# A change to a kernel

A Trainium2 kernel in Tile. Each change is traced through the code before it is run; then its result is given, and at the end why.

## The inputs

From the reference program:

~~~python
D_MODEL = 1024
BATCH = 1
SEQ = 512
DEPTH = 1
SB_HEADS = 8
SB_HEAD_DIM = 64
SB_WIDTH = SB_HEADS * SB_HEAD_DIM
SB_BLOCK = 128
GDN_HEADS = 4
GDN_HEAD_DIM = 128
GDN_WIDTH = GDN_HEADS * GDN_HEAD_DIM
GDN_CHUNK = 64
CONV_K = 4
EPS = 1e-6
SPLIT_SIZES = (3 * SB_WIDTH, SB_WIDTH, 3 * GDN_WIDTH, GDN_WIDTH, GDN_HEADS, GDN_HEADS, D_MODEL, D_MODEL)
N_IN = 3 * SB_WIDTH + SB_WIDTH + 3 * GDN_WIDTH + GDN_WIDTH + 2 * GDN_HEADS + 2 * D_MODEL
DIFF_HEADS = 4
DIFF_HEAD_DIM = 64
DIFF_WIDTH = DIFF_HEADS * 2 * DIFF_HEAD_DIM
FOX_HEADS = 8
FOX_HEAD_DIM = 64
FOX_WIDTH = FOX_HEADS * FOX_HEAD_DIM
MIX_WIDTH = DIFF_WIDTH + FOX_WIDTH
IN_COLS = 3 * DIFF_WIDTH + 3 * FOX_WIDTH + FOX_HEADS
D_FF = 4 * D_MODEL
N_BUCKETS = 32
MAX_DISTANCE = 128
Q_BLOCK = 128
NEG = -1e30
_drawn_inputs = setup_inputs
def setup_inputs(seed=0):
    out = dict(first_inputs(seed))
    for name, value in second_inputs(seed + 1).items():
        if name != "x":
            out[name + "_2"] = value
    return out
def setup_inputs(seed=0):
    import zlib
    import numpy as np
    out = dict(_drawn_inputs(seed))
    spreads = {}
    factors = {'b_f_2': 39.216, 'lam_q1_2': 26.158, 'lam_k1_2': 2.782, 'lam_q2_2': 8.0, 'lam_k2_2': 8.0}
    for name, (base, spread) in spreads.items():
        noise = np.random.default_rng([zlib.crc32(name.encode()), seed]).standard_normal(out[name].shape)
        drawn = base * np.exp(spread * noise) if base else spread * noise
        out[name] = __import__('jax').numpy.asarray(drawn.astype(out[name].dtype))
    for name, factor in factors.items():
        out[name] = (out[name] * factor).astype(out[name].dtype)
    return out
~~~

## The kernel

This version passes the check below. Parts that the changes do not touch are left out, as marked.

~~~python
import math
from contextlib import ExitStack
import concourse.bass as bass
import concourse.tile as tile
from concourse import mybir
from concourse._compat import with_exitstack
F32 = mybir.dt.float32
F32R = mybir.dt.float32r
AF = mybir.ActivationFunctionType
ALU = mybir.AluOpType
P = 128
S = 512
D = 1024
NT = S // P
KD = D // P
# ... lines 16 to 18 left out
HD = 64
HG = 4
HF = 4
N_BUCKETS = 32
# ... lines 23 to 25 left out
class Net:
# ... lines 27 to 46 stand in the diff
        c = lambda n, shape, dt=F32: cp.tile(list(shape), dt, tag=n, name=n)
# ... lines 48 to 65 left out
        nc.vector.tensor_copy(self.ones_r, self.ones)
# ... lines 67 to 73 stand in the diff
        nc.gpsimd.memset(self.eps, EPS)
# ... lines 75 to 97 left out
    def bcast_row(self, ap, n, tag, bufs=1):
        t = self.t(self.cp, [P, n], F32, tag, bufs)
        self.nc.sync.dma_start(out=t, in_=ap.unsqueeze(0).to_broadcast([P, n]))
        return t
    def load_w(self, src, r0, c0, n=256, extra=None, nk=4):
        nc = self.nc
        ne = extra[1] if extra else 0
        rows = slice(r0, r0 + nk * P)
        raw = self.t(self.wp, [P, nk, n + ne], F32, "raw", 3)
        nc.sync.dma_start(
            out=raw[:, :, :n], in_=src[rows, c0:c0 + n].rearrange("(k p) n -> p k n", p=P)
        )
        if extra:
            nc.sync.dma_start(
                out=raw[:, :, n:],
                in_=src[rows, extra[0]:extra[0] + ne].rearrange("(k p) n -> p k n", p=P),
            )
        hi = self.t(self.wp, [P, nk, n + ne], F32R, "whi", 2)
        lo = self.t(self.wp, [P, nk, n + ne], F32R, "wlo", 2)
        nc.scalar.copy(hi, raw)
# ... lines 118 to 124 stand in the diff
        for i, (lh, ll, rh, rl) in enumerate(pairs):
# ... lines 126 to 138 stand in the diff
        ps = self.bank("mm")
# ... lines 140 to 147 stand in the diff
        nc = self.nc
        if scale is None:
            nc.scalar.copy(hi, ps)
            nc.vector.tensor_sub(lo, ps, hi.bitcast(F32))
        else:
            nc.scalar.activation(hi, ps, AF.Copy, scale=scale)
            nc.vector.scalar_tensor_tensor(
                out=lo, in0=ps, scalar=scale, in1=hi.bitcast(F32), op0=ALU.mult, op1=ALU.subtract
            )
    def sigmoid(self, s, x):
        nc = self.nc
        nc.scalar.activation(s, x, AF.Abs)
        nc.scalar.activation(s, s, AF.Exp, scale=-1.0)
# ... lines 161 to 168 stand in the diff
        nc = self.nc
        l = self.small(n)
        nc.scalar.activation(l, ss, AF.Ln, bias=self.eps, scale=1.0 / d)
# ... lines 172 to 178 stand in the diff
        nc.scalar.activation(h, x, AF.Square, accum_out=ss)
# ... lines 180 to 186 stand in the diff
            o = (slice(None), slice(4 * g, 4 * g + 4), slice(t * P, (t + 1) * P))
            self.split_ps(hT[0][o], hT[1][o], ps.rearrange("p (k n) -> p k n", k=4))
    def block1(self):
        nc, tc, a = self.nc, self.tc, self.a
        with ExitStack() as ctx:
# ... lines 192 to 201 stand in the diff
        w_in = a["w_in"][0]
        hT = self.hT
# ... lines 204 to 210 stand in the diff
        dt = self.bcast_row(a["dt_bias"][0], HG, "dt")
        self.gnw = self.bcast_row(a["gdn_norm_w"][0], GD, "gnw")
        self.gate = self.t(lp, [P, NT, S], F32, "s8")
# ... lines 214 to 234 left out
        nc.scalar.activation(l, l, AF.Ln, bias=1.0)
# ... lines 236 to 249 left out
        for which in "kqv":
            c0, ct0, f = dst[which]
            for u in range(2):
                w = self.load_cols(w_in, c0 + 256 * u)
                for j in range(2):
# ... lines 255 to 261 left out
                    acc = f(h)
                    nc.scalar.activation(acc, ps, AF.Copy, scale=tap(3))
                    for i in range(3):
                        nc.vector.scalar_tensor_tensor(
                            out=acc, in0=xp[:, i:i + S], scalar=tap(i), in1=acc,
# ... lines 267 to 286 stand in the diff
                    else:
                        nc.scalar.activation(r, r, AF.Exp, scale=-0.5, bias=self.lnqs)
                    nc.vector.tensor_mul(src, src, r)
    def g_chain(self):
        nc, tc, a, lp = self.nc, self.tc, self.a, self.lp
        N = NT * HG
# ... lines 293 to 299 stand in the diff
        ed = self.t(lp, [P, 3 * N], F32, "ed")
        nc.scalar.activation(ed, ps[:, :3 * N], AF.Exp)
        eg, er, et = ed[:, :N], ed[:, N:2 * N], ed[:, 2 * N:]
        be = self.t(lp, [P, N], F32, "be")
# ... lines 304 to 306 left out
        vb = self.t(lp, [P, NT, HG, P], F32, "s4")
# ... lines 308 to 314 stand in the diff
        M = self.t(lp, [P, NT, HG, P], F32, "s1")
        pitch = P * P + P
# ... lines 317 to 335 stand in the diff
                fill=0.0, base=0, channel_multiplier=1,
            )
            nc.gpsimd.tensor_tensor(out=v4(dec), in0=v4(dec), in1=bcol(self.beta, c), op=ALU.mult)
            nc.gpsimd.affine_select(
                out=v4(decT), in_=v4(decT), pattern=[[0, HG], [1, P]], compare_op=ALU.is_ge,
# ... lines 341 to 347 stand in the diff
                    nc.tensor.matmul(
                        pv[:, e], self.kq[:, h, 0, ck], self.kq[:, h, :, ck], start=True, stop=True
                    )
                hh = slice(2 * hp, 2 * hp + 2)
                nc.vector.tensor_tensor(out=M[:, c, hh], in0=pv[:, :, 0], in1=v4(dec)[:, hh], op=ALU.mult)
                nc.vector.tensor_tensor(out=intra[:, c, hh], in0=pv[:, :, 1], in1=v4(decT)[:, hh], op=ALU.mult)
# ... lines 354 to 360 stand in the diff
            nc.vector.tensor_tensor(out=kdec[:, c], in0=v4(ps), in1=bcol(er, c), op=ALU.mult)
        B = 16
        mb = self.t(lp, [P, B, B], F32, "mb")
        md_ap = md
        src = bass.AP(tensor=md_ap.tensor, offset=md_ap.offset, ap=[[B * P + B, P], [P, B], [1, B]])
# ... lines 366 to 388 left out
            in_=xd.rearrange("(n b) (r j) -> (b r) n j", b=8, j=P),
# ... lines 390 to 410 stand in the diff
                    out=E[:, c], in0=v4(pe), scalar=-1.0, in1=E[:, c], op0=ALU.mult, op1=ALU.add
                )
                nc.vector.scalar_tensor_tensor(
                    out=Dm[:, c], in0=v4(pd), scalar=-1.0, in1=Dm[:, c], op0=ALU.mult, op1=ALU.add
# ... lines 415 to 428 stand in the diff
            nc.scalar.activation(E[:H, c, :, H:], pv, AF.Copy, scale=-1.0)
        on = self.t(lp, [P, NT, HG, P], F32, "s6")
        st = None
        for c in range(NT):
# ... lines 433 to 468 stand in the diff
            if c:
                nc.vector.tensor_add(o, po, oi)
            else:
# ... lines 472 to 478 stand in the diff
            r = self.rstd(ss, HG, GD)
            nc.vector.tensor_tensor(
# ... lines 481 to 510 stand in the diff
            for t in range(NT):
                ps = self.proj_a(w, t, hT, 256)
# ... lines 513 to 548 stand in the diff
            nc.vector.scalar_tensor_tensor(
                out=l[:, :n], in0=z[:, :n], scalar=0.0, in1=l[:, :n], op0=ALU.max, op1=ALU.add
            )
            for kb, o, w in grp:
                m = (kb + 1) * P - q0(kb)
                nc.gpsimd.affine_select(
# ... lines 555 to 567 stand in the diff
            grp = self.SBG[gi]
            z = zs[gi]
            n = sum(w for _, _, w in grp)
            for kb, o, w in grp:
                for j in range(kb, NT):
                    gj, oj, wj = off[j]
                    lhs = self.ntri_r if j == kb else self.nones_r
                    oo = o + q0(j) - q0(kb)
                    for part in sps[gj]:
                        nc.tensor.matmul(
# ... lines 578 to 584 stand in the diff
                nc.gpsimd.affine_select(
# ... lines 586 to 593 stand in the diff
            for kb, o, w in grp:
                for vi, part in ((0, hi), (0, lo), (1, hi)):
                    nmm += 1
                    nc.tensor.matmul(
# ... lines 598 to 607 stand in the diff
        self.sgd = self.t(self.dp, [2, KD // 2, P, 2, S], F32, "sgd")
        for u in range(4):
            for which, c0 in enumerate((4104, 5128)):
# ... lines 611 to 617 stand in the diff
        nc, a, lp = self.nc, self.a, self.lp
# ... lines 619 to 639 left out
        pw = self.bcast_row(a["post_norm_w"][0], D, "nw")
# ... lines 641 to 649 stand in the diff
        ss = self.small(NT * 4, "ss", 2)
        for u in range(4):
            wu = self.load_cols(w, 256 * u)
            for t in range(NT):
                ps = self.bank("mm")
# ... lines 655 to 661 stand in the diff
                nc.vector.tensor_mul(y(t)[:, c], ps[:, :256], pw[:, c])
        for t in range(NT):
            s1 = self.small(1)
            nc.vector.tensor_reduce(out=s1, in_=ss[:, 4 * t:4 * t + 4], axis=mybir.AxisListType.X, op=ALU.add)
            r = self.rstd(s1, 1, D)
            x = self.x[:, t]
            nc.vector.scalar_tensor_tensor(out=x, in0=y(t), scalar=r, in1=x, op0=ALU.mult, op1=ALU.add)
    def block2(self):
        nc, tc, a = self.nc, self.tc, self.a
# ... lines 671 to 677 stand in the diff
                self.norm_T(self.x[:, t], wb, self.hT, t)
            self.tables2()
            self.attn2()
    def new_hT(self):
# ... lines 682 to 693 stand in the diff
        nc.vector.tensor_reduce(out=le, in_=pv, axis=mybir.AxisListType.X, op=ALU.add)
# ... lines 695 to 698 left out
        self.sg = self.t(lp, [P, 1], F32, "sg")
# ... lines 700 to 702 left out
        nc.vector.tensor_scalar(self.mean_r, self.ones, 1.0 / (2 * HD), None, ALU.mult)
        NB = N_BUCKETS
# ... lines 705 to 711 stand in the diff
        nc.sync.dma_start(out=oh, in_=a["onehot"])
        self.bias = self.t(lp, [P, HF, S], F32, "bias")
# ... lines 714 to 720 stand in the diff
# ... lines 721 to 725 left out
    def attn2(self):
        nc, a, lp = self.nc, self.a, self.lp
        w_in = a["w_in_2"][0]
        hT = self.hT
        def values(c0, extra=None):
            v = self.t(lp, [P, 2, NT, S], F32R, "v", 2)
            ex = None
            if extra:
                ex = self.t(lp, [P, NT, extra[1]], F32, "fl")
            for u in range(2):
                w = self.load_cols(w_in, c0 + 256 * u, extra=extra if u == 0 else None)
                n = 256 + (extra[1] if extra and u == 0 else 0)
                for t in range(NT):
                    ps = self.proj_a(w, t, hT, n)
                    c = slice(u * 256, (u + 1) * 256)
                    self.split_ps(v[:, 0, t, c], v[:, 1, t, c], ps[:, :256])
# ... lines 742 to 798 stand in the diff
        )
        nc.scalar.activation(s[:, :n], s[:, :n], AF.Exp, bias=m, scale=-1.0, accum_out=s1)
# ... lines 801 to 807 stand in the diff
# ... lines 808 to 811 left out
    def weighted(self, po, v, vc, hf):
        nc = self.nc
        a = self.aT[hf]
        nk = 2 * hf + 2
        for kb in range(nk):
            for x, (vi, ai) in enumerate(((0, 0), (0, 1), (1, 0))):
                nc.tensor.matmul(
                    po[:, 2 * P * hf:2 * P * (hf + 1)], v[:, vi, kb, vc], a[:, ai, kb],
# ... lines 820 to 826 stand in the diff
            n = (i + 1) * P
            sums = self.small(2)
# ... lines 829 to 836 left out
            nc.vector.scalar_tensor_tensor(
                out=p[0][:, :n], in0=p[0][:, :n], scalar=r[:, 0:1], in1=p[1][:, :n],
                op0=ALU.mult, op1=ALU.add,
            )
# ... lines 841 to 857 stand in the diff
        nc.scalar.copy(mixd[:, 0, h], r)
        nc.vector.tensor_sub(mixd[:, 1, h], r, mixd[:, 0, h].bitcast(F32))
    def fox_cum(self, fl):
        nc, a, lp = self.nc, self.a, self.lp
        F = 2 * HF
# ... lines 863 to 867 left out
        l = self.small(N, "fz", 4)
        nc.vector.scalar_tensor_tensor(out=l, in0=y, scalar=-1.0, in1=y, op0=ALU.mult, op1=ALU.min)
# ... lines 870 to 876 stand in the diff
# ... lines 877 to 880 left out
# ... lines 881 to 890 stand in the diff
    def fox_head(self, pr, e, qk, fv, mixf):
# ... lines 892 to 903 stand in the diff
                out=d, in_=d, pattern=[[-1, P]], compare_op=ALU.is_ge, fill=NEG, base=0, channel_multiplier=1
            )
            ps = self.scores(qk, pe, i)
            s1 = self.small(1)
            p = self.softmax(ps, fb[:, :n], n, s1)
            r = self.small(1)
            nc.vector.reciprocal(r, s1)
            nc.vector.tensor_scalar(p[:, :n], p[:, :n], r, None, ALU.mult)
# ... lines 912 to 918 stand in the diff
        nc, tc, a = self.nc, self.tc, self.a
        w_up, w_down = a["w_up_2"][0], a["w_down_2"][0]
        KF = w_up.shape[1] // P
# ... lines 922 to 933 stand in the diff
                bank = [None, None]
# ... lines 935 to 938 left out
                for j in range(2):
# ... lines 940 to 943 left out
                    us.append(ut)
            y0 = self.t(lp, [P, NT, S], F32, "y0")
# ... lines 946 to 960 stand in the diff
# ... lines 961 to 963 left out
                        else:
                            pend.append(step)
# ... lines 966 to 974 stand in the diff
                    s1 = self.small(1)
# ... lines 976 to 984 left out
        k, uh, ul, wh, wl = step
# ... lines 986 to 989 left out
    def build(self, upto=2):
        tc, ctx, nc, a = self.tc, self.ctx, self.nc, self.a
        self.cp = ctx.enter_context(tc.tile_pool(name="const", bufs=1))
# ... lines 993 to 1009 stand in the diff
# ... lines 1010 to 1017 left out
    half = N_BUCKETS // 2
# ... lines 1019 to 1047 left out
    shape = arrays["x"].shape
# ... lines 1049 to 1053 left out
~~~

## The check

Each version is built for the chip and then run in the instruction-level simulator with its race detector on. The run must end, and the outputs must be finite and agree with the reference within bounds. A version can fail by a data race, a semaphore race, a deadlock, NaN or inf, wrong values, a read of memory that it has not written, or a refusal by the build. The simulator fills memory that was never written with NaN and refuses most reads of bytes that still belong to an earlier tile. Tile gives a tile its slot at its first write; tiles of one tag take their slots in the order in which the code first writes them, while other ready work may be reordered; a deadlock over slots is found when the kernel is built. The race detector takes semaphore waits and drains, with what follows from them, as order. Queue order serves between TensorE's matmuls and transposes, except in the row-tile case below; on another engine it does not order a compute instruction's write after an earlier compute instruction's read, whatever the distance. It also counts as data races, when nothing orders them, two engines on one PSUM bank and 32-partition quadrant, reads included; two matmuls from different row tiles of one tiling mode into one bank and quadrant; and two Pool instructions in which different Q7 cores both read or both write the same 16 partitions, the cores being counted from each operand's start partition. A wait on an engine's compute instruction covers its earlier compute instructions. Most reads of SBUF or PSUM bytes last written under another tensor's name are refused, padding included.

## Change 1, to the kernel above

~~~diff
--- before.py
+++ after.py
@@ -27,20 +27,22 @@
     def __init__(self, ctx, tc, a, out):
         self.ctx, self.tc, self.nc, self.a, self.out = ctx, tc, tc.nc, a, out
         self.n = 0
-        self.bufs = {"tmp": 5, "tr": 4, "sgt": 2}
     def nm(self, s):
         self.n += 1
         return f"{s}_{self.n}"
     def t(self, pool, shape, dt, tag, bufs=1):
         return pool.tile(list(shape), dt, tag=tag, bufs=bufs, name=self.nm(tag))
-    def tmp(self, n=S, dt=F32, tag=None):
-        if tag is None:
-            tag = "tmp" if dt == F32 else "tr"
+    def tmp(self, tag, n=S, dt=F32):
         return self.t(self.tp, [P, n], dt, tag, self.bufs.get(tag, 1))
-    def small(self, n, tag="sm", bufs=8):
+    def small(self, n, tag="sm", bufs=16):
         return self.t(self.tp, [P, n], F32, tag, bufs)
     def bank(self, tag):
-        return self.t(self.ps, [P, S], F32, tag, {"mm": 2, "b": 6}[tag])
+        return self.t(self.ps, [P, S], F32, tag, self.banks[tag])
+    def psum(self, ctx, **banks):
+        self.banks = banks
+        self.ps = ctx.enter_context(
+            self.tc.tile_pool(name=self.nm("ps"), bufs=1, space=bass.MemoryType.PSUM)
+        )
     def consts(self):
         nc, a = self.nc, self.a
         cp = self.cp
@@ -67,7 +69,7 @@
         self.nones_r = c("nones_r", [P, P], F32R)
         nc.vector.tensor_scalar(self.nones_r, self.ones, -1.0, None, ALU.mult)
         self.ntri_r = c("ntri_r", [P, P], F32R)
-        tr = self.tmp(P)
+        tr = c("tr", [P, P])
         nc.vector.tensor_add(tr, self.gt, self.ident)
         nc.vector.tensor_scalar(self.ntri_r, tr, -1.0, None, ALU.mult)
         self.eps = c("eps", [P, 1])
@@ -118,7 +120,8 @@
         nc.vector.tensor_sub(lo, raw, hi.bitcast(F32))
         return hi, lo
     def load_cols(self, src, c0, rows=D, n=256, extra=None):
-        return [self.load_w(src, r0, c0, n, extra) for r0 in range(0, rows, 512)]
+        nk = 1024 // n
+        return [self.load_w(src, r0, c0, n, extra, nk) for r0 in range(0, rows, nk * P)]
     def mm3(self, ps, pairs, first=True):
         nc = self.nc
         n = len(pairs)
@@ -126,13 +129,19 @@
             nc.tensor.matmul(ps, lh, rh, start=(first and i == 0), stop=False, skip_group_check=not first)
             nc.tensor.matmul(ps, lh, rl, start=False, stop=False, skip_group_check=not first)
             nc.tensor.matmul(ps, ll, rh, start=False, stop=(i == n - 1), skip_group_check=not first)
+    @staticmethod
+    def ktiles(w):
+        b = 0
+        for wh, wl in w:
+            yield b, wh, wl
+            b += wh.shape[1]
     def proj_b(self, w, j, rhs, n0=0, n1=S, ps=None):
         ps = self.bank("mm") if ps is None else ps
         rh, rl = rhs
         c = slice(j * P, (j + 1) * P)
         self.mm3(ps[:, n0:n1], [
-            (w[k // 4][0][:, k % 4, c], w[k // 4][1][:, k % 4, c], rh[:, k, n0:n1], rl[:, k, n0:n1])
-            for k in range(4 * len(w))
+            (wh[:, k, c], wl[:, k, c], rh[:, b + k, n0:n1], rl[:, b + k, n0:n1])
+            for b, wh, wl in self.ktiles(w) for k in range(wh.shape[1])
         ])
         return ps
     def proj_a(self, w, t, lhs, n):
@@ -140,8 +149,8 @@
         lh, ll = lhs
         c = slice(t * P, (t + 1) * P)
         self.mm3(ps[:, :n], [
-            (lh[:, k, c], ll[:, k, c], w[k // 4][0][:, k % 4, :n], w[k // 4][1][:, k % 4, :n])
-            for k in range(4 * len(w))
+            (lh[:, b + k, c], ll[:, b + k, c], wh[:, k, :n], wl[:, k, :n])
+            for b, wh, wl in self.ktiles(w) for k in range(wh.shape[1])
         ])
         return ps
     def split_ps(self, hi, lo, ps, scale=None):
@@ -161,8 +170,8 @@
         nc.scalar.activation(s, s, AF.Ln, bias=1.0)
         nc.vector.scalar_tensor_tensor(out=s, in0=x, scalar=0.0, in1=s, op0=ALU.min, op1=ALU.subtract)
         nc.scalar.activation(s, s, AF.Exp)
-    def silu(self, x):
-        s = self.tmp()
+    def silu(self, x, tag):
+        s = self.tmp(tag)
         self.sigmoid(s, x)
         self.nc.vector.tensor_mul(x, x, s)
     def rstd(self, ss, n, d):
@@ -172,7 +181,7 @@
         r = self.small(n)
         nc.scalar.activation(r, l, AF.Exp, scale=-0.5)
         return r
-    def norm_T(self, x, wb, hT, t):
+    def norm_T(self, x, wb, hT, t, bank="t"):
         nc = self.nc
         h = self.t(self.wp, [P, D], F32, "h", 2)
         ss = self.small(1)
@@ -180,7 +189,7 @@
         r = self.rstd(ss, 1, D)
         nc.vector.scalar_tensor_tensor(out=h, in0=x, scalar=r, in1=wb, op0=ALU.mult, op1=ALU.mult)
         for g in range(2):
-            ps = self.bank("b")
+            ps = self.bank(bank)
             for j in range(4):
                 f = (4 * g + j) * P
                 nc.tensor.transpose(ps[:, j * P:(j + 1) * P], h[:, f:f + P], self.ident)
@@ -192,10 +201,16 @@
             lp = ctx.enter_context(tc.tile_pool(name="l1", bufs=1))
             self.lp = lp
             self.tp = ctx.enter_context(tc.tile_pool(name="l1t", bufs=1))
+            self.psum(ctx, mm=2, t=2, z=3, o=1)
+            self.bufs = {"g": 4, "l": 2, "av": 2, "ah": 2, "al": 2, "gsb": 2, "sgt": 1}
+            wb = self.bcast_row(a["pre_norm_w"][0], D, "nw")
+            self.new_hT()
+            for t in range(NT):
+                self.norm_T(self.x[:, t], wb, self.hT, t)
             self.g_proj()
             self.g_chain()
+            self.merges()
             self.sb()
-            self.merges()
             self.tail1()
     def g_proj(self):
         nc, a, lp = self.nc, self.a, self.lp
@@ -204,7 +219,7 @@
         cw = self.t(lp, [48, P], F32, "cw")
         nc.scalar.dma_start(out=cw, in_=a["conv_w"][0].rearrange("i (c p) -> (i c) p", p=P))
         self.taps = self.t(lp, [P, 48], F32, "taps")
-        ps = self.bank("b")
+        ps = self.bank("t")
         nc.tensor.transpose(ps[:, :48], cw, self.ident[:48, :48])
         nc.vector.tensor_copy(self.taps, ps[:, :48])
         al = self.bcast_row(a["a_log"][0], HG, "al")
@@ -267,20 +282,20 @@
                             op0=ALU.mult, op1=ALU.add,
                         )
             for h in range(HG):
-                self.silu(f(h))
+                self.silu(f(h), "g")
             if which != "v":
                 for h in range(HG):
                     src = f(h)
-                    sq = self.tmp()
+                    sq = self.tmp("g")
                     nc.scalar.activation(sq, src, AF.Square)
-                    hi = self.tmp(dt=F32R)
-                    lo = self.tmp(dt=F32R)
+                    hi = self.tmp("ah", dt=F32R)
+                    lo = self.tmp("al", dt=F32R)
                     nc.gpsimd.tensor_scalar(hi, sq, 1.0, 0.0, ALU.mult, ALU.add)
                     nc.vector.tensor_sub(lo, sq, hi.bitcast(F32))
-                    ps = self.bank("b")
+                    ps = self.bank("t")
                     nc.tensor.matmul(ps, self.ones_r, hi, start=True, stop=False)
                     nc.tensor.matmul(ps, self.ones_r, lo, start=False, stop=True)
-                    r = self.tmp()
+                    r = self.tmp("g")
                     nc.scalar.activation(r, ps, AF.Ln, bias=self.eps)
                     if which == "k":
                         nc.scalar.activation(r, r, AF.Exp, scale=-0.5)
@@ -293,7 +308,7 @@
         v4 = lambda ap: ap.rearrange("p (h d) -> p h d", h=HG)
         bcol = lambda t, c: t[:, c * HG:(c + 1) * HG].unsqueeze(2).to_broadcast([P, HG, P])
         bmask = lambda m: m.unsqueeze(1).to_broadcast([P, HG, P])
-        ps = self.bank("b")
+        ps = self.bank("t")
         nc.tensor.matmul(ps[:, 0:N], self.le, self.g, start=True, stop=True)
         nc.tensor.matmul(ps[:, N:2 * N], self.gt, self.g, start=True, stop=True)
         nc.tensor.matmul(ps[:, 2 * N:3 * N], self.ones, self.g, start=True, stop=True)
@@ -308,7 +323,7 @@
         intra = self.t(lp, [P, NT, HG, P], F32, "s5")
         for c in range(NT):
             ck = slice(c * P, (c + 1) * P)
-            ps = self.bank("b")
+            ps = self.bank("t")
             for h in range(HG):
                 nc.tensor.transpose(ps[:, h * P:(h + 1) * P], self.vT[:, h, ck], self.ident)
             nc.vector.tensor_tensor(out=vb[:, c], in0=v4(ps), in1=bcol(self.beta, c), op=ALU.mult)
@@ -317,19 +332,19 @@
         md = self.t(self.dp, [N, pitch], F32, "md")
         for c in range(NT):
             ck = slice(c * P, (c + 1) * P)
-            gs = self.tmp()
+            gs = self.tmp("g")
             nc.gpsimd.tensor_tensor(
                 out=v4(gs), in0=bmask(self.gt), in1=bcol(self.g, c), op=ALU.mult
             )
-            ps = self.bank("b")
+            ps = self.bank("t")
             nc.tensor.matmul(ps, self.le, gs, start=True, stop=True)
-            dec = self.tmp()
+            dec = self.tmp("g")
             nc.scalar.activation(dec, ps, AF.Exp)
-            ps = self.bank("b")
+            ps = self.bank("t")
             for h in range(HG):
                 hs = slice(h * P, (h + 1) * P)
                 nc.tensor.matmul(ps[:, hs], gs[:, hs], self.le, start=True, stop=True)
-            decT = self.tmp()
+            decT = self.tmp("g")
             nc.scalar.activation(decT, ps, AF.Exp)
             nc.gpsimd.affine_select(
                 out=v4(dec), in_=v4(dec), pattern=[[0, HG], [-1, P]], compare_op=ALU.is_gt,
@@ -341,7 +356,7 @@
                 fill=0.0, base=0, channel_multiplier=-1,
             )
             for hp in range(2):
-                ps = self.bank("b")
+                ps = self.bank("t")
                 pv = ps.rearrange("p (h w d) -> p h w d", h=2, w=2)
                 for e in range(2):
                     h = 2 * hp + e
@@ -354,7 +369,7 @@
             nc.sync.dma_start(
                 out=md[c * HG:(c + 1) * HG, 0:P * P].rearrange("h (i j) -> i h j", j=P), in_=M[:, c]
             )
-            ps = self.bank("b")
+            ps = self.bank("t")
             for h in range(HG):
                 nc.tensor.transpose(ps[:, h * P:(h + 1) * P], self.kq[:, h, 0, ck], self.ident)
             nc.vector.tensor_tensor(out=kbe[:, c], in0=v4(ps), in1=bcol(be, c), op=ALU.mult)
@@ -390,21 +405,21 @@
         )
         E = self.t(lp, [P, NT, HG, P], F32, "s7")
         for c in range(NT):
-            ps = self.bank("b")
+            ps = self.bank("t")
             for h in range(HG):
                 nc.tensor.transpose(ps[:, h * P:(h + 1) * P], Dm[:, c, h], self.ident)
             nc.scalar.copy(E[:, c], v4(ps))
         for s in (16, 32):
             for c in range(NT):
-                ps = self.bank("b")
+                ps = self.bank("t")
                 for h in range(HG):
                     nc.tensor.matmul(ps[:, h * P:(h + 1) * P], M[:, c, h], E[:, c, h], start=True, stop=True)
-                um = self.tmp()
+                um = self.tmp("g")
                 nc.vector.tensor_tensor(out=v4(um), in0=v4(ps), in1=bmask(self.pair[s]), op=ALU.mult)
-                pe = self.bank("b")
+                pe = self.bank("t")
                 for h in range(HG):
                     nc.tensor.matmul(pe[:, h * P:(h + 1) * P], Dm[:, c, h], um[:, h * P:(h + 1) * P], start=True, stop=True)
-                pd = self.bank("b")
+                pd = self.bank("t")
                 for h in range(HG):
                     nc.tensor.matmul(pd[:, h * P:(h + 1) * P], um[:, h * P:(h + 1) * P], Dm[:, c, h], start=True, stop=True)
                 nc.vector.scalar_tensor_tensor(
@@ -415,14 +430,14 @@
                 )
         H = P // 2
         for c in range(NT):
-            ps = self.bank("b")
+            ps = self.bank("t")
             pv = ps[:H, :HG * H].rearrange("p (h d) -> p h d", h=HG)
             for h in range(HG):
                 nc.tensor.matmul(pv[:, h], M[H:, c, h, :H], E[H:, c, h, H:], start=True, stop=True)
-            um = self.tmp()
+            um = self.tmp("g")
             uv = um[:H, :HG * H].rearrange("p (h d) -> p h d", h=HG)
             nc.scalar.copy(uv, pv)
-            ps = self.bank("b")
+            ps = self.bank("t")
             pv = ps[:H, :HG * H].rearrange("p (h d) -> p h d", h=HG)
             for h in range(HG):
                 nc.tensor.matmul(pv[:, h], Dm[:H, c, h, :H], uv[:, h], start=True, stop=True)
@@ -433,36 +448,36 @@
             ck = slice(c * P, (c + 1) * P)
             hs = [slice(h * P, (h + 1) * P) for h in range(HG)]
             if c:
-                ps = self.bank("b")
+                ps = self.bank("t")
                 for h in range(HG):
                     nc.tensor.matmul(ps[:, hs[h]], kbe[:, c, h], E[:, c, h], start=True, stop=True)
-                nwT = self.tmp()
+                nwT = self.tmp("g")
                 nc.scalar.activation(nwT, ps, AF.Copy, scale=-1.0)
-            pv = self.bank("b")
+            pv = self.bank("t")
             for h in range(HG):
                 nc.tensor.matmul(pv[:, hs[h]], E[:, c, h], vb[:, c, h], start=True, stop=(c == 0))
                 if c:
                     nc.tensor.matmul(pv[:, hs[h]], nwT[:, hs[h]], st[:, hs[h]], start=False, stop=True)
-            vn = self.tmp()
+            vn = self.tmp("g")
             nc.scalar.copy(vn, pv)
             if c:
-                po = self.bank("b")
+                po = self.bank("o")
                 for h in range(HG):
                     nc.tensor.matmul(po[:, hs[h]], self.kq[:, h, 1, ck], st[:, hs[h]], start=True, stop=True)
-                oi = self.tmp()
+                oi = self.tmp("g")
                 nc.vector.tensor_tensor(out=v4(oi), in0=v4(po), in1=bcol(eg, c), op=ALU.mult)
             if c < NT - 1:
-                pst = self.bank("b")
+                pst = self.bank("t")
                 for h in range(HG):
                     nc.tensor.matmul(pst[:, hs[h]], kdec[:, c, h], vn[:, hs[h]], start=True, stop=True)
                 ns = self.t(self.wp, [P, S], F32, "h", 2)
                 if c:
-                    sd = self.tmp()
+                    sd = self.tmp("g")
                     nc.vector.tensor_tensor(out=v4(sd), in0=v4(st), in1=bcol(et, c), op=ALU.mult)
                     nc.vector.tensor_add(ns, pst, sd)
                 else:
                     nc.vector.tensor_copy(ns, pst)
-            po = self.bank("b")
+            po = self.bank("o")
             for h in range(HG):
                 nc.tensor.matmul(po[:, hs[h]], intra[:, c, h], vn[:, hs[h]], start=True, stop=True)
             o = on[:, c].rearrange("p h d -> p (h d)")
@@ -472,7 +487,7 @@
                 nc.vector.tensor_copy(o, po)
             if c < NT - 1:
                 st = ns
-            sq = self.tmp()
+            sq = self.tmp("g")
             nc.gpsimd.tensor_tensor(out=sq, in0=o, in1=o, op=ALU.mult)
             ss = self.small(HG)
             nc.vector.tensor_reduce(out=ss, in_=v4(sq), axis=mybir.AxisListType.X, op=ALU.add)
@@ -481,30 +496,30 @@
                 out=on[:, c], in0=on[:, c], in1=r.unsqueeze(2).to_broadcast([P, HG, P]), op=ALU.mult
             )
         for c in range(NT):
-            self.silu(self.gate[:, c])
+            self.silu(self.gate[:, c], "g")
         self.oT = (self.t(lp, [P, HG, S], F32R, "s7"), self.t(lp, [P, HG, S], F32R, "s1"))
         for c in range(NT):
             o = on[:, c]
             gw = self.gate[:, c].rearrange("p (h d) -> p h d", h=HG)
             nc.gpsimd.tensor_tensor(out=gw, in0=gw, in1=bmask(self.gnw), op=ALU.mult)
             nc.vector.tensor_mul(o, o, gw)
-            ps = self.bank("b")
+            ps = self.bank("t")
             for h in range(HG):
                 nc.tensor.transpose(ps[:, h * P:(h + 1) * P], o[:, h], self.ident)
             ck = slice(c * P, (c + 1) * P)
             self.split_ps(self.oT[0][:, :, ck], self.oT[1][:, :, ck], v4(ps))
+    def qk_tile(self, pool, tag, bufs, w_in, cq, ck):
+        qk = self.t(pool, [P, 4, S], F32R, tag, bufs)
+        for i, (c0, scale) in enumerate(((ck, None), (cq, HD ** -0.5))):
+            w = self.load_cols(w_in, c0, n=P)
+            ps = self.proj_b(w, 0, self.hT)
+            b = 2 * (1 - i)
+            self.split_ps(qk[:, b], qk[:, b + 1], ps, scale)
+        return qk
     def sb(self):
         nc, a, lp = self.nc, self.a, self.lp
         w_in = a["w_in"][0]
         hT = self.hT
-        self.gsb = self.t(lp, [P, HG, S], F32, "s9")
-        for u in range(2):
-            w = self.load_cols(w_in, 1536 + 256 * u)
-            for j in range(2):
-                ps = self.proj_b(w, j, hT)
-                nc.vector.tensor_copy(self.gsb[:, 2 * u + j], ps)
-        for c in range(HG):
-            self.silu(self.gsb[:, c])
         v = self.t(self.big, [P, 2, NT, S], F32R, "xr")
         for u in range(2):
             w = self.load_cols(w_in, 1024 + 256 * u)
@@ -513,36 +528,36 @@
                 c = slice(u * 256, (u + 1) * 256)
                 self.split_ps(v[:, 0, t, c], v[:, 1, t, c], ps[:, :256])
         self.osb = (self.t(lp, [P, HG, S], F32R, "s5"), self.t(lp, [P, HG, S], F32R, "s8"))
-        for u in range(2):
-            qk = [self.t(lp, [P, 4, S], F32R, f"s{3 + j}") for j in range(2)]
-            for i, c0 in enumerate((512, 0)):
-                w = self.load_cols(w_in, c0 + 256 * u)
-                for j in range(2):
-                    ps = self.proj_b(w, j, hT)
-                    b = 2 * (1 - i)
-                    if i == 0:
-                        self.split_ps(qk[j][:, 2], qk[j][:, 3], ps)
-                    else:
-                        self.split_ps(qk[j][:, 0], qk[j][:, 1], ps, scale=HD ** -0.5)
-            for j in range(2):
-                for e in range(2):
-                    self.sb_head(2 * u + j, e, qk[j], v)
+        def prep(p):
+            qk = self.qk_tile(lp, f"s{3 + p % 2}", 1, w_in, P * p, 512 + P * p)
+            w = self.load_cols(w_in, 1536 + P * p, n=P)
+            ps = self.proj_b(w, 0, hT)
+            g = self.tmp("gsb")
+            self.sigmoid(g, ps)
+            nc.vector.tensor_mul(g, g, ps)
+            return qk, g
+        pairs = [prep(0), prep(1)]
+        for p in range(HG):
+            for e in range(2):
+                self.sb_head(p, e, *pairs[p], v)
+            if p + 2 < HG:
+                pairs.append(prep(p + 2))
     SBG = (((3, 0, 256), (2, 256, 256)), ((1, 0, 384),), ((0, 0, 512),))
-    def sb_head(self, p, e, qk, v):
+    def sb_head(self, p, e, qk, gate, v):
         nc, lp = self.nc, self.lp
         pe = slice(e * HD, (e + 1) * HD)
         q0 = lambda kb: min(kb, 2) * P
         off = {}
         zs, sps = [], []
         for gi, grp in enumerate(self.SBG):
-            z = self.bank("b")
+            z = self.bank("z")
             n = sum(w for _, _, w in grp)
             for kb, o, w in grp:
                 off[kb] = (gi, o, w)
                 kc = slice(kb * P, (kb + 1) * P)
                 qc = slice(q0(kb), S)
                 self.mm3(z[:, o:o + w], [(qk[pe, 2, kc], qk[pe, 3, kc], qk[pe, 0, qc], qk[pe, 1, qc])], first=(o == 0))
-            l = self.tmp()
+            l = self.tmp("l")
             nc.scalar.activation(l[:, :n], z[:, :n], AF.Abs)
             nc.scalar.activation(l[:, :n], l[:, :n], AF.Exp, scale=-1.0)
             nc.scalar.activation(l[:, :n], l[:, :n], AF.Ln, bias=1.0)
@@ -555,13 +570,13 @@
                     out=l[:, o:o + m], in_=l[:, o:o + m], pattern=[[1, m]], compare_op=ALU.is_gt,
                     fill=0.0, base=q0(kb) - kb * P, channel_multiplier=-1,
                 )
-            hi = self.tmp(n, F32R, tag=f"sph{gi}")
-            lo = self.tmp(n, F32R, tag=f"spl{gi}")
+            hi = self.tmp(f"sph{gi}", n, F32R)
+            lo = self.tmp(f"spl{gi}", n, F32R)
             nc.gpsimd.tensor_scalar(hi, l[:, :n], 1.0, 0.0, ALU.mult, ALU.add)
             nc.vector.tensor_sub(lo, l[:, :n], hi.bitcast(F32))
             zs.append(z)
             sps.append((hi, lo))
-        ps = self.bank("b")
+        ps = self.bank("o")
         order = (2, 1, 0)
         nmm = 0
         for gi in order:
@@ -578,7 +593,7 @@
                             z[:, oo:oo + wj], lhs, part[:, oj:oj + wj], start=False,
                             stop=(j == NT - 1 and part is sps[gj][1]), skip_group_check=True,
                         )
-            av = self.tmp()
+            av = self.tmp("av")
             nc.scalar.activation(av[:, :n], z[:, :n], AF.Exp)
             for kb, o, w in grp:
                 m = (kb + 1) * P - q0(kb)
@@ -586,8 +601,8 @@
                     out=av[:, o:o + m], in_=av[:, o:o + m], pattern=[[1, m]], compare_op=ALU.is_gt,
                     fill=0.0, base=q0(kb) - kb * P, channel_multiplier=-1,
                 )
-            hi = self.tmp(n, F32R)
-            lo = self.tmp(n, F32R)
+            hi = self.tmp("ah", n, F32R)
+            lo = self.tmp("al", n, F32R)
             nc.gpsimd.tensor_scalar(hi, av[:, :n], 1.0, 0.0, ALU.mult, ALU.add)
             nc.vector.tensor_sub(lo, av[:, :n], hi.bitcast(F32))
             vc = slice(p * P, (p + 1) * P)
@@ -598,10 +613,10 @@
                         ps[:, q0(kb):], v[:, vi, kb, vc], part[:, o:o + w], start=(nmm == 1),
                         stop=(nmm == 12), skip_group_check=True,
                     )
-        o = self.tmp()
-        nc.vector.tensor_mul(o[pe, :], ps[pe, :], self.gsb[pe, p])
-        nc.scalar.copy(self.osb[0][pe, p], o[pe, :])
-        nc.vector.tensor_sub(self.osb[1][pe, p], o[pe, :], self.osb[0][pe, p].bitcast(F32))
+        o = gate[pe]
+        nc.vector.tensor_mul(o, o, ps[pe])
+        nc.scalar.copy(self.osb[0][pe, p], o)
+        nc.vector.tensor_sub(self.osb[1][pe, p], o, self.osb[0][pe, p].bitcast(F32))
     def merges(self):
         nc, a = self.nc, self.a
         w_in = a["w_in"][0]
@@ -611,7 +626,7 @@
                 w = self.load_cols(w_in, c0 + 256 * u)
                 for j in range(2):
                     ps = self.proj_b(w, j, self.hT)
-                    s = self.tmp(tag="sgt")
+                    s = self.tmp("sgt")
                     self.sigmoid(s, ps)
                     nc.sync.dma_start(out=self.sgd[which, u, :, j], in_=s)
     def tail1(self):
@@ -641,9 +656,9 @@
         self.out_proj(
             a["w_out"][0],
             lambda k, t: (mg[k // 4][0][:, k % 4, t * P:(t + 1) * P], mg[k // 4][1][:, k % 4, t * P:(t + 1) * P]),
-            pw, (("s5", 1), ("s8", 1)),
-        )
-    def out_proj(self, w, lhs, pw, ytags):
+            pw, (("s5", 1), ("s8", 1)), "l",
+        )
+    def out_proj(self, w, lhs, pw, ytags, sqtag):
         nc = self.nc
         yt = [self.t(self.lp, [P, 2, D], F32, tag, bufs) for tag, bufs in ytags]
         y = lambda t: yt[t // 2][:, t % 2]
@@ -655,7 +670,7 @@
                 self.mm3(ps[:, :256], [
                     (*lhs(k, t), wu[k // 4][0][:, k % 4], wu[k // 4][1][:, k % 4]) for k in range(KD)
                 ])
-                sq = self.tmp(256)
+                sq = self.tmp(sqtag, 256)
                 i = t * 4 + u
                 nc.scalar.activation(sq, ps[:, :256], AF.Square, accum_out=ss[:, i:i + 1])
                 c = slice(256 * u, 256 * (u + 1))
@@ -671,7 +686,8 @@
         with ExitStack() as ctx:
             self.lp = ctx.enter_context(tc.tile_pool(name="l2", bufs=1))
             self.tp = ctx.enter_context(tc.tile_pool(name="l2t", bufs=1))
-            self.bufs = {"tmp": 6, "tr": 2}
+            self.psum(ctx, mm=2, z=2, t=2, o=2)
+            self.bufs = {"s": 6}
             wb = self.bcast_row(a["ln_attn_pre_2"][0], D, "nw")
             self.new_hT()
             for t in range(NT):
@@ -682,12 +698,12 @@
         self.hT = (self.t(self.big, [P, KD, S], F32R, "hTh"), self.t(self.big, [P, KD, S], F32R, "hTl"))
     def tables2(self):
         nc, a, lp = self.nc, self.a, self.lp
-        lv = self.tmp(4 * HD)
+        lv = self.tmp("s", 4 * HD)
         lq = lv.rearrange("p (w v d) -> p w v d", w=2, v=2)
         for v, names in enumerate((("lam_q1_2", "lam_q2_2"), ("lam_k1_2", "lam_k2_2"))):
             for w, name in enumerate(names):
                 nc.sync.dma_start(out=lq[:, w, v], in_=a[name][0].unsqueeze(0).to_broadcast([P, HD]))
-        pr = self.tmp(2 * HD)
+        pr = self.tmp("s", 2 * HD)
         pv = pr.rearrange("p (w d) -> p w d", w=2)
         nc.vector.tensor_mul(pv, lq[:, :, 0], lq[:, :, 1])
         le = self.small(2)
@@ -705,7 +721,7 @@
         rb = self.t(lp, [NB + 1, HF], F32, "rb")
         nc.sync.dma_start(out=rb[:NB], in_=a["rel_bias_2"])
         nc.gpsimd.memset(rb[NB:], NEG)
-        rw = self.t(self.tp, [NB + 1, HF, P], F32, "tmp", 6)
+        rw = self.t(self.tp, [NB + 1, HF, P], F32, "s", 6)
         nc.vector.tensor_copy(rw, rb.unsqueeze(2).to_broadcast([NB + 1, HF, P]))
         W = S + P
         oh = self.t(self.wp, [NB + 1, W], F32, "h", 2)
@@ -714,7 +730,7 @@
         for h in range(HF):
             r = self.t(self.wp, [P, W], F32, "h", 2)
             for c0, c1 in ((0, S), (S, W)):
-                ps = self.bank("b")
+                ps = self.bank("t")
                 nc.tensor.matmul(ps[:, :c1 - c0], rw[:, h], oh[:, c0:c1], start=True, stop=True)
                 nc.scalar.copy(r[:, c0:c1], ps[:, :c1 - c0])
             rd = self.t(self.dp, [P, W], F32, f"rd{h}")
@@ -742,57 +758,56 @@
                     if n > 256:
                         nc.vector.tensor_copy(ex[:, t], ps[:, 256:n])
             return v, ex
-        def qk_unit(cq, ck, u):
-            qk = [self.t(lp, [P, 4, S], F32R, "qk", 2) for j in range(2)]
-            for i, c0 in enumerate((ck, cq)):
-                w = self.load_cols(w_in, c0 + 256 * u)
-                for j in range(2):
-                    ps = self.proj_b(w, j, hT)
-                    if i == 0:
-                        self.split_ps(qk[j][:, 2], qk[j][:, 3], ps)
-                    else:
-                        self.split_ps(qk[j][:, 0], qk[j][:, 1], ps, scale=HD ** -0.5)
-            return qk
         self.aT = []
         for hf in range(2):
             t = self.t(lp, [P, 2, 2 * hf + 2, 2 * P], F32R, f"aT{hf}")
-            z = self.tmp(P)
+            z = self.tmp("s", P)
             nc.gpsimd.memset(z, 0.0)
             for w in range(2):
                 nc.vector.tensor_copy(t[:, w, 2 * hf + 1, 0:P], z)
             self.aT.append(t)
         mixd = self.t(lp, [P, 2, HF, S], F32R, "mixd")
         dv, _ = values(2 * S)
-        for u in range(2):
-            qk = qk_unit(0, S, u)
-            for j in range(2):
-                self.diff_head(2 * u + j, qk[j], dv, mixd)
-        fv, fl = values(5 * S, extra=(6 * S, 2 * HF))
-        self.fox_cum(fl)
-        mixf = None
-        for u in range(2):
-            qk = qk_unit(3 * S, 4 * S, u)
-            if mixf is None:
-                mixf = self.t(lp, [P, 2, HF, S], F32R, "v", 2)
-            for j in range(2):
-                for e in range(2):
-                    self.fox_head(2 * u + j, e, qk[j], fv, mixf)
+        qk = lambda c0, p: self.qk_tile(lp, "qk", 3, w_in, c0 + P * p, c0 + S + P * p)
+        tiles = [qk(0, 0), qk(0, 1), qk(0, 2)]
+        done = None
+        for h in range(HF):
+            po = self.diff_head(h, tiles[h], dv)
+            if done:
+                self.diff_norm(*done, mixd)
+            done = (h, po)
+            if h == 0:
+                tiles.append(qk(0, 3))
+            if h == 1:
+                fv, fl = values(5 * S, extra=(6 * S, 2 * HF))
+            if h == 2:
+                tiles = tiles[:4] + [qk(3 * S, 0)]
+                self.fox_cum(fl)
+            if h == 3:
+                tiles.append(qk(3 * S, 1))
+                self.diff_norm(*done, mixd)
+        mixf = self.t(lp, [P, 2, HF, S], F32R, "v", 2)
+        for p in range(HF):
+            for e in range(2):
+                self.fox_head(p, e, tiles[4 + p], fv, mixf)
+            if p + 2 < HF:
+                tiles.append(qk(3 * S, p + 2))
         pw = self.bcast_row(a["ln_attn_post_2"][0], D, "nw")
         mix = lambda k: (mixd if k < 4 else mixf)
         self.out_proj(
             a["w_out_2"][0],
             lambda k, t: tuple(mix(k)[:, w, k % 4, t * P:(t + 1) * P] for w in range(2)),
-            pw, (("qk", 2), ("qk", 2)),
+            pw, (("qk", 3), ("qk", 3)), "s",
         )
     def scores(self, qk, pe, i):
-        ps = self.bank("b")
+        ps = self.bank("z")
         n = max(2 * P, (i + 1) * P)
         qc = slice(i * P, (i + 1) * P)
         self.mm3(ps[:, :n], [(qk[pe, 0, qc], qk[pe, 1, qc], qk[pe, 2, :n], qk[pe, 3, :n])])
         return ps
     def softmax(self, ps, bias, n, s1):
         nc = self.nc
-        s = self.tmp()
+        s = self.tmp("s")
         m = self.small(1)
         nc.vector.tensor_tensor_reduce(
             s[:, :n], ps[:, :n], bias, -1.0, 3.0e38, ALU.add, ALU.min, m
@@ -801,7 +816,7 @@
         return s
     def transposed(self, p, i):
         nc = self.nc
-        ps = self.bank("b")
+        ps = self.bank("t")
         for kb in range(i + 1):
             c = slice(kb * P, (kb + 1) * P)
             nc.tensor.transpose(ps[:, c], p[:, c], self.ident)
@@ -820,7 +835,7 @@
                     start=(hf == 0 and kb == 0 and x == 0), stop=(kb == nk - 1 and x == 2),
                     skip_group_check=True,
                 )
-    def diff_head(self, h, qk, dv, mixd):
+    def diff_head(self, h, qk, dv):
         nc = self.nc
         po = None
         for i in range(NT):
@@ -841,17 +856,21 @@
             self.transposed(p[0], i)
             if i % 2:
                 if po is None:
-                    po = self.bank("b")
+                    po = self.bank("o")
                 self.weighted(po, dv, slice(h * P, (h + 1) * P), i // 2)
-        sq = self.tmp()
+        return po
+    def diff_norm(self, h, po, mixd):
+        nc = self.nc
+        t = self.t(self.wp, [P, 2, S], F32, "h", 2)
+        sq, r = t[:, 0], t[:, 1]
         nc.scalar.activation(sq, po, AF.Square)
-        hi, lo = self.tmp(dt=F32R), self.tmp(dt=F32R)
+        t = self.t(self.wp, [P, 2, S], F32R, "h", 2)
+        hi, lo = t[:, 0], t[:, 1]
         nc.scalar.copy(hi, sq)
         nc.vector.tensor_sub(lo, sq, hi.bitcast(F32))
-        ps = self.bank("b")
+        ps = self.bank("o")
         nc.tensor.matmul(ps, self.mean_r, hi, start=True, stop=False)
         nc.tensor.matmul(ps, self.mean_r, lo, start=False, stop=True)
-        r = self.tmp()
         nc.scalar.activation(r, ps, AF.Ln, bias=self.eps)
         nc.scalar.activation(r, r, AF.Exp, scale=-0.5)
         nc.vector.scalar_tensor_tensor(out=r, in0=po, scalar=self.sg, in1=r, op0=ALU.mult, op1=ALU.mult)
@@ -870,7 +889,7 @@
         nc.scalar.activation(l, l, AF.Exp)
         nc.scalar.activation(l, l, AF.Ln, bias=1.0)
         nc.vector.scalar_tensor_tensor(out=l, in0=y, scalar=0.0, in1=l, op0=ALU.min, op1=ALU.subtract)
-        ps = self.bank("b")
+        ps = self.bank("t")
         nc.tensor.matmul(ps[:, :N], self.le, l, start=True, stop=True)
         nc.tensor.matmul(ps[:, N:2 * N], self.ones, l, start=True, stop=True)
         tot = self.small(N, "fz", 4)
@@ -881,10 +900,10 @@
         nc.vector.tensor_copy(cum[:, :F], ps[:, :F])
         nc.vector.tensor_add(cum[:, F:], ps[:, F:N], tot[:, :N - F])
         self.cum = v3(cum)
-        ps = self.bank("b")
+        ps = self.bank("t")
         for c in range(NT):
             nc.tensor.transpose(ps[:F, c * P:(c + 1) * P], self.cum[:, c], self.ident)
-        row = self.t(self.tp, [F, S], F32, "tmp", 6)
+        row = self.t(self.tp, [F, S], F32, "s", 6)
         nc.scalar.activation(row, ps[:F], AF.Copy, scale=-1.0)
         self.rowd = self.t(self.dp, [F, S], F32, "rowd")
         nc.sync.dma_start(out=self.rowd, in_=row)
@@ -892,12 +911,13 @@
         nc = self.nc
         pe = slice(e * HD, (e + 1) * HD)
         h = 2 * pr + e
-        nck = self.t(self.tp, [P, S], F32, "nck", 2)
+        nck = self.t(self.wp, [P, S], F32, "h", 2)
         nc.sync.dma_start(out=nck, in_=self.rowd[h].unsqueeze(0).to_broadcast([P, S]))
         po = None
+        fbs = self.t(self.lp, [P, NT, S], F32, "bias")
         for i in range(NT):
             n = (i + 1) * P
-            fb = self.tmp()
+            fb = fbs[:, i]
             nc.scalar.activation(fb[:, :n], nck[:, :n], AF.Identity, bias=self.cum[:, i, h:h + 1])
             d = fb[:, n - P:n]
             nc.gpsimd.affine_select(
@@ -912,7 +932,7 @@
             self.transposed(p, i)
             if i % 2:
                 if po is None:
-                    po = self.bank("b")
+                    po = self.bank("o")
                 self.weighted(po, fv, slice(pr * P, (pr + 1) * P), i // 2)
         self.split_ps(mixf[pe, 0, pr], mixf[pe, 1, pr], po[pe, :])
     def mlp(self):
@@ -922,12 +942,13 @@
         with ExitStack() as ctx:
             lp = ctx.enter_context(tc.tile_pool(name="l3", bufs=1))
             self.lp = self.tp = lp
-            self.bufs = {"tmp": 4, "uh": 5, "ul": 5}
+            self.psum(ctx, mm=4, o=4)
+            self.bufs = {"s": 4, "uh": 5, "ul": 5}
             wb = self.bcast_row(a["ln_mlp_pre_2"][0], D, "nw")
             pw = self.bcast_row(a["ln_mlp_post_2"][0], D, "nw")
             self.new_hT()
             for t in range(NT):
-                self.norm_T(self.x[:, t], wb, self.hT, t)
+                self.norm_T(self.x[:, t], wb, self.hT, t, "o")
             us = []
             for u in range(KF // 2):
                 w = self.load_cols(w_up, 256 * u)
@@ -946,15 +967,15 @@
             ss = self.small(2 * NT, "ss", 2)
             H = D // 2
             for half in range(2):
-                acc = [self.bank(b) for b in (("b", "b", "b", "b") if half == 0 else ("b", "b", "mm", "mm"))]
+                acc = [self.bank(b) for b in (("o",) * 4 if half == 0 else ("mm",) * 4)]
                 hc = slice(half * H, (half + 1) * H)
                 last = KF - 4 if half else KF
                 pend = []
                 for k2 in range(0, KF, 2):
                     wh, wl = self.load_w(w_down, k2 * P, half * H, n=H, nk=2)
                     for k in (k2, k2 + 1):
-                        uh = self.tmp(dt=F32R, tag="uh")
-                        ul = self.tmp(dt=F32R, tag="ul")
+                        uh = self.tmp("uh", dt=F32R)
+                        ul = self.tmp("ul", dt=F32R)
                         nc.scalar.copy(uh, us[k])
                         nc.vector.tensor_sub(ul, us[k], uh.bitcast(F32))
                         step = (k, uh, ul, wh[:, k - k2], wl[:, k - k2])
@@ -966,9 +987,9 @@
                 for t in range(NT):
                     for step in pend:
                         self.down(acc[t], step, t, KF)
-                    sq = self.tmp()
+                    sq = self.tmp("s")
                     nc.scalar.activation(sq, acc[t], AF.Square, accum_out=ss[:, 2 * t + half:2 * t + half + 1])
-                    y = y0[:, t] if half == 0 else self.tmp()
+                    y = y0[:, t] if half == 0 else self.tmp("s")
                     nc.vector.tensor_mul(y, acc[t], pw[:, hc])
                     if half == 0:
                         continue
@@ -993,17 +1014,13 @@
         self.wp = ctx.enter_context(tc.tile_pool(name="w", bufs=1))
         self.big = ctx.enter_context(tc.tile_pool(name="big", bufs=1))
         self.tp = self.wp
-        self.ps = ctx.enter_context(tc.tile_pool(name="ps", bufs=1, space=bass.MemoryType.PSUM))
         self.dp = ctx.enter_context(tc.tile_pool(name="dram", bufs=1, space=bass.MemoryType.DRAM))
         nc.scalar.preload_act_table_set("natural_log_exp_and_others")
         x = self.t(self.big, [P, NT, D], F32, "xr")
         for t in range(NT):
             nc.sync.dma_start(out=x[:, t], in_=a["x"][0, t * P:(t + 1) * P, :])
         self.consts()
-        wb = self.bcast_row(a["pre_norm_w"][0], D, "nw")
-        self.hT = (self.t(self.big, [P, KD, S], F32R, "hTh"), self.t(self.big, [P, KD, S], F32R, "hTl"))
-        for t in range(NT):
-            self.norm_T(x[:, t], wb, self.hT, t)
+        self.x = x
         self.block1()
         if upto == 1:
             for t in range(NT):
~~~

### Trace

1. Hunks in order.
- `__init__`/`tmp`/`small`/`bank`/`psum`: `tmp` needs a tag, `small` has 16 slots, PSUM pool is per block with counts in `self.banks`.
- `tr` becomes a constant tile.
- `load_cols`: `nk = 1024 // n`; `ktiles`, `proj_b`, `proj_a` walk by shape.
- `silu`, `norm_T`: take a tag or bank name.
- `block1`: banks mm=2, t=2, z=3, o=1; norms moved in; `merges` before `sb`.
- `g_proj`, `g_chain`: tags "g", "ah", "al"; banks "t", "o".
- `qk_tile`, `sb`, `sb_head`: per-pair tiles, gate tile "gsb", in-place product.
- `merges`, `out_proj`: "sgt" with 1 slot, square tag passed in.
- `block2`: banks mm=2, z=2, t=2, o=2; tag "s" 6.
- `attn2`: qk has 3 slots, `diff_norm` is split from `diff_head` and deferred; fox bias rows go into tag "bias", `nck` into "h".
- `mlp`: mm=4, o=4. `build`: `self.x = x`, no PSUM pool.

2. Weight loads. For n=128, nk=8: raw is [128, 8, 128], 4 KiB, and the range over 1024 rows yields one piece. For n=256, nk=4 and two pieces, so `wu[k // 4]` in `out_proj` is right. `ktiles` yields b=0 then b=4, so rhs index b+k covers 0..7. Indices agree.

3. Space. Block 1 before: 5+4+2 tiles of 2 KiB plus "s9" of 8 KiB, 30 KiB. After: 4+2+2+2+2+2+1 = 15 tiles, 30 KiB. Block 2 before: 6+2+2 tiles plus two qk, 36 KiB; after: 6 tiles plus three qk, 36 KiB. Growth is `tr`, 512 bytes, and eight more small slots. The total cannot be formed from the printed lines. PSUM: 2+2+3+1, 2+2+2+2 and 4+4 are each 8 banks, which is what the Trainium skill's PSUM page gives per partition.

4. Does `g_chain` fit two "t" banks? In the merge loop `ps` is read into `um` and freed; `pe` and `pd` then take both slots, and neither waits on a third. In the recurrence at c=1: `ps` frees after `nwT`, `pv` after `vn`, then `pst`. The "o" bank: the first `po` is freed by `oi`, and the second `po` follows. Nothing before `oi` needs the second. "g" at c=1: nwT, vn, oi, sd are four; sq comes after nwT's release by the `pv` matmuls. This fits.

5. `sb`: prep(0) and prep(1) write s3 and s4; prep(2) comes after both heads of pair 0, so s3 is released by then. "gsb" with 2 slots follows the same pattern. Columns: k from 512+128p into index 2, q scaled into index 0, gate from 1536+128p, as before. `sigmoid(g, ps)` then `g*ps` is silu. The product `nc.vector.tensor_mul(o, o, ps[pe])` has one PSUM input and one SBUF input, both at the same start partition; legal for VectorE. Each head holds three z banks and one o bank, and next head's writes wait for releases that depend only on earlier work. "l" has 2 slots, each freed by its `lo` subtraction.

6. x and `v` share "xr". `norm_T` reads x before `v` is written, so Tile orders them. Whether `tail1` rebinds `self.x` is in omitted lines. `merges` before `sb` reads only hT and weights; its single "sgt" slot waits on its DMA out, which depends on nothing later.

7. `attn2` slots. qk tiles: 0, 1, 2 fill three slots; `qk(0, 3)` comes after head 0, `qk(3 * S, 0)` after head 2, `qk(3 * S, 1)` after head 3; each has an old tile already released. "v": dv, fv, then mixf after head 3 frees dv. These close.

8. "o" banks in `attn2`: how many are live at once? The pool is `self.psum(ctx, mm=2, z=2, t=2, o=2)`. Trip h=0: `po = self.bank("o")`, first written by `weighted` at i=1; call it po0. `done` is None, so no norm runs; `done = (0, po0)`. Trip h=1: `diff_head(1)` writes po1, the second slot. Then `diff_norm(0, po0)` runs `ps = self.bank("o")`, the third tile of the tag, first written by `nc.tensor.matmul(ps, self.mean_r, hi, ...)`.

9. Can a slot be free for that `ps`? po0 is read by Square before it, but again after it: `nc.vector.scalar_tensor_tensor(out=r, in0=po, scalar=self.sg, in1=r, ...)`, where r comes from `nc.scalar.activation(r, ps, AF.Ln, bias=self.eps)`. So po0's release depends on `ps` being written. po1 is read only in `diff_norm(1)`, whose last read needs its own "o" bank, a tile later in tag order than this `ps`. So po1 cannot be released first either. Could `ps` be written before po1? First writes within a tag go in code order: po0, po1, ps. No reordering helps. The cycle is closed: ps waits for a slot, po0 waits for ps, po1 waits for a later tile.

10. Remaining places. `diff_norm` takes two "h" tiles, two slots, both live together, and no third is needed inside it. `fox_head` writes `fbs` in "bias", 8 KiB like the old tile, each row i written by the activation over n before being read. The `mlp` banks: half 0 uses four "o", half 1 four "mm", after the up projections finish; `norm_T` on "o" frees each bank in turn. No second cycle appears there.

11. Weighing. The third "o" tile in a two-bank tag is certain on every schedule and is met when block 2 is scheduled, at build, before any value is simulated. Block 1 shows nothing earlier. Omitted lines in `tail1` and `consts` leave some doubt about an earlier refusal. The forecast is a slot deadlock found by the build.

Verdict before the run: it deadlocks (chance of passing: 4 in 100).

### Result

The version deadlocked.

~~~text
DeadlockException: Deadlock detected!
Tile nw_1444_7983 (needed by I-7984, InstDMACopy from kernel.py::102) is waiting for a slot of tag 'nw' of pool 'const' (bufs=1); all of that tag's slots are held by nw_1371_7445.
Tile o_1003_5715 (needed by I-5716, InstMatmult from kernel.py::872) is waiting for a slot of tag 'o' of pool 'ps_811' (bufs=2); all of that tag's slots are held by o_936_5438, o_982_5634.
Tile h_1063_6100 (needed by I-6101, InstActivation from kernel.py::866) is waiting for a slot of tag 'h' of pool 'w' (bufs=2); all of that tag's slots are held by h_1001_5710, h_1002_5712.
Tile t_1111_6290 (needed by I-6291, InstMatmult from kernel.py::822) is waiting for a slot of tag 't' of pool 'ps_811' (bufs=2); all of that tag's slots are held by t_1092_6230, t_1101_6256.
Tile z_1152_6486 (needed by I-6487, InstMatmult from kernel.py::129) is waiting for a slot of tag 'z' of pool 'ps_811' (bufs=2); all of that tag's slots are held by z_1139_6438, z_1145_6458.
Tile qk_1254_6938 (needed by I-6970, InstTensorCopy from kernel.py::159) is waiting for a slot of tag 'qk' of pool 'l2' (bufs=3); all of that tag's slots are held by qk_1066_6113, qk_1124_6350, qk_1191_6651.
Tile whi_1390_7576 (needed by I-7578, InstTensorCopy from kernel.py::119) is waiting for a slot of tag 'whi' of pool 'w' (bufs=2); all of that tag's slots are held by whi_1376_7452, whi_1379_7458.
Tile raw_1406_7704 (needed by I-7705, InstDMACopy from kernel.py::109) is waiting for a slot of tag 'raw' of pool 'w' (bufs=3); all of that tag's slots are held by raw_1389_7574, raw_1392_7580, raw_1403_7698.
If the tiles on a line above must be live at the same time, raise bufs= for their tag or give some of them another tag.
  line 1067, in kernel: with _tile.TileContext(nc) as tc:
~~~

## Trying a fix

Steps 8 and 9 found this fault: `o_1003_5715` is the `ps` of `diff_norm(0)`, while `o_936_5438` and `o_982_5634` are po0 and po1. A repair must take that `ps` from a tag whose holders need no later "o" bank; "t" qualifies.

~~~diff
--- before.py
+++ after.py
@@ -869,5 +869,5 @@
         nc.scalar.copy(hi, sq)
         nc.vector.tensor_sub(lo, sq, hi.bitcast(F32))
-        ps = self.bank("o")
+        ps = self.bank("t")
         nc.tensor.matmul(ps, self.mean_r, hi, start=True, stop=False)
         nc.tensor.matmul(ps, self.mean_r, lo, start=False, stop=True)
~~~

Earlier "t" banks are released by `transposed`'s copies, so `ps` gets a slot and the `Ln` frees it again. Then po0 is released before po2 needs its slot, and each later norm follows the same pattern. The eight PSUM banks stay as they are. The risk is a fault hidden behind this one, in `fox_head`, its reuse of "bias" and "h", or `mlp`; none shows in the printed lines. Chance of passing: 87 in 100.

The patched version passed the check.

The run confirms the cure: with the norm's `ps` on "t", the patched version builds and passes the check; it was not run on a chip. Deferred norms and bank counts stay. A later head's transposes now share two "t" banks with the norm. The forecast's "`transposed`'s copies" rests on left-out lines. Tag "z" or "mm" looks open too, though no run tested either. The try's "A repair must" is too strong: running each norm before the next head, as before the change, or moving a bank from another tag to "o" would also break this cycle, though neither was run.

## Why change 1 failed

The deciding rule is how Tile hands out slots: tiles of a tag are first written in code order, and a slot is free only after its tile's last use. Before the change each head ran its own norm before the next head began, and `po` and `ps` drew on six "b" banks. Deferring the norm put the next head's `po` between them, in a tag of two.

On a chip. The build stops while the instructions are being ordered, so no program exists and nothing reaches a chip.

The trace in hindsight. The forecast was right, and steps 8 and 9 decided it. In step 3, "Growth is `tr`, 512 bytes" is false: the old `tr = self.tmp(P)` already stood in pool "w" under tag "tmp", which had five slots, so one constant tile takes less space, not more. Step 3 left the space total open and step 6 left `tail1` open, on left-out lines. The patched version changes only the tag of one PSUM tile and passes, so it settles both. It likewise bears out step 10's finding of no second cycle.

To carry over. When a change defers the consumer of a tile, in PSUM or SBUF, until after the next producer, count the live tiles of that tag at the consumer. Include any tile of that tag that the consumer itself opens before its last read of the old tile.
